# A change to a kernel

A Trainium2 kernel in raw Bass. Each change is traced through the code before it is run; then its result is given, and at the end why.

## The inputs

From the reference program:

~~~python
D_MODEL = 2048
BATCH = 1
SEQ = 256
DEPTH = 2
N_META = 16
N_A = DEPTH // 2
N_B = DEPTH - N_A
HG_KDIM = 128
HG_HEADS = D_MODEL // HG_KDIM
HG_FDIM = HG_HEADS * HG_KDIM
HG_VDIM = D_MODEL // HG_HEADS
CHUNK = 64
FOX_HEADS = 16
FOX_HDIM = D_MODEL // FOX_HEADS
Q_BLOCK = 128
EPS = 1e-6
MASK_VALUE = -1e30
DEPTH_2 = 1
D_MIX = D_MODEL
CONV_CH = D_MIX // 2
HEAD_DIM = 64
N_Q_HEADS = (D_MIX - CONV_CH) // HEAD_DIM
N_KV_HEADS = 2
GQA_GROUP = N_Q_HEADS // N_KV_HEADS
ATTN_CH = N_Q_HEADS * HEAD_DIM
KV_CH = N_KV_HEADS * HEAD_DIM
IN_COLS = 2 * CONV_CH + ATTN_CH + 2 * KV_CH
CONV_K = 31
WINDOW = 128
BLOCK = 128
ROT_DIM = HEAD_DIM // 4
ROPE_THETA = 500000.0
N_KEYS = 128
N_EXPERTS = N_KEYS * N_KEYS
PEER_HEADS = 8
PEER_KEY_DIM = 256
PEER_HALF = PEER_KEY_DIM // 2
PEER_TOPK = 16
PEER_CHUNK = 128
_drawn_inputs = setup_inputs
def setup_inputs(seed=0):
    out = dict(first_inputs(seed))
    for name, value in second_inputs(seed + 1).items():
        if name != "x":
            out[name + "_2"] = value
    return out
def setup_inputs(seed=0):
    import zlib
    import numpy as np
    out = dict(_drawn_inputs(seed))
    spreads = {}
    factors = {'gamma_lb': 3.989,
     'a_out_norm': 2.921,
     'kv_norm': 5.494,
     'fox_b_f': 3.08,
     'fox_k_norm': 7.097,
     'b_norm': 5.394,
     'b_q_norm': 7.122,
     'norm1_g_2': 9.299,
     'conv_ln_g_2': 28.96,
     'conv_ln_b_2': 30.04,
     'q_norm_g_2': 31.841,
     'k_norm_g_2': 32.836,
     'attn_sinks_2': 57.656,
     'norm2_g_2': 21.488,
     'b_in_2': 8.0,
     'conv_dw_b_2': 8.0}
    for name, (base, spread) in spreads.items():
        noise = np.random.default_rng([zlib.crc32(name.encode()), seed]).standard_normal(out[name].shape)
        drawn = base * np.exp(spread * noise) if base else spread * noise
        out[name] = __import__('jax').numpy.asarray(drawn.astype(out[name].dtype))
    for name, factor in factors.items():
        out[name] = (out[name] * factor).astype(out[name].dtype)
    return out
~~~

## The kernel

This version passes the check below. Parts that the changes do not touch are left out, as marked.

~~~python
from contextlib import ExitStack
import numpy as np
import concourse.bass as bass
from concourse import mybir
ALU = mybir.AluOpType
ACT = mybir.ActivationFunctionType
F32 = mybir.dt.float32
F32R = mybir.dt.float32r
BF16 = mybir.dt.bfloat16
U32 = mybir.dt.uint32
I32 = mybir.dt.int32
AX_X = mybir.AxisListType.X
P = 128
D = 2048
KT = D // P
META = 16
SEQ = 256
L = META + SEQ
HEADS = 16
# ... lines 20 to 59 left out
for _name, _n in (("a_norm", KT), ("gamma0", KT), ("gamma1", KT), ("a_out_norm", HEADS), ("kv_norm", KT),
# ... lines 61 to 68 left out
for _name, _n in (("ident", P), ("ones", P), ("iota", SUBKEYS),
                  ("onehot", HEADS), ("freq", 1), ("eps", 1), ("one", 1)):
# ... lines 71 to 74 left out
TAB_H = MASK_H + L
# ... lines 76 to 78 left out
def constants():
    c = np.zeros((P, N_CONSTS), np.float32)
# ... lines 81 to 85 left out
    put("ones", 1.0)
    rot = np.zeros((P, P), np.float32)
    freq = np.zeros((P, 1), np.float32)
# ... lines 89 to 95 left out
    reset = np.ones(L, np.float32)
# ... lines 97 to 99 left out
    onehot = np.zeros((P, HEADS), np.float32)
# ... lines 101 to 103 left out
    put("eps", EPS)
    put("one", 1.0)
    m = np.zeros((P, TAB_H + MASK_F + TAB_S), np.float32)
# ... lines 107 to 112 left out
    k1, k2 = np.arange(META + P)[None, :], np.arange(L)[None, :]
# ... lines 114 to 128 left out
def within(i, n):
    return not static(i) or 0 <= i < n
# ... lines 131 to 133 left out
    def link(self, ins):
        ins.then_inc(self.sem, 1)
        self.n += 1
        self.eng.wait_ge(self.sem, self.base + self.n)
# ... lines 138 to 158 left out
    def next(self):
        t = Tile.__new__(Tile)
        t.k = T_CONV if static(self.n) and self.n == T_WOUT - 1 else self.k + 1
        t.q = (self.q + 1) % 4
        t.m = self.m + (self.q == 3)
        t.n = self.n + 1
        return t
def build(nc, hT_in, params_in, consts_in, masks_in, pos_in, keys_in, w_in, u_in, v_in, out):
    with ExitStack() as ctx:
        def sem(name):
            return ctx.enter_context(nc.semaphore(name))
        def tensor(stack, name, shape, dt=F32, **kw):
            return stack.enter_context(nc.sbuf_tensor(name, shape, dt, **kw))
        params = tensor(ctx, "params", [P, N_PARAMS])
        consts = tensor(ctx, "consts", [P, N_CONSTS])
        rinv = tensor(ctx, "rinv", [P, L])
        root = tensor(ctx, "root", [P, L])
# ... lines 176 to 178 left out
        with ExitStack() as st:
            e.coef_hi = tensor(st, "e_coef_hi", [P, 2, SEQ], F32R)
        with ExitStack() as st:
            e.rest = tensor(st, "e_rest", [P, 2, SEQ])
        sq2 = tensor(ctx, "sq2", [P, 2, L])
        with ExitStack() as st:
            wlo = tensor(st, "wlo", [P, 4, D], F32R)
        raw = tensor(ctx, "raw", [P, 4, D])
        zt = tensor(ctx, "zeros", [P, P], F32R)
        token = tensor(ctx, "token", [P, 24])
        whi = tensor(ctx, "whi", [P, 4, D // 2], F32R)
        hT = tensor(ctx, "hT", [P, KT, L])
        with ExitStack() as st:
            xn1 = tensor(st, "xn1", [P, KT, SEQ])
        xb = (tensor(ctx, "xb_hi", [P, KT, L], F32R), tensor(ctx, "xb_lo", [P, KT, L], F32R))
        innermost = ExitStack()
        xa = (tensor(innermost, "xa_hi", [P, KT, L], F32R), tensor(innermost, "xa_lo", [P, KT, L], F32R))
        bank = [ctx.enter_context(nc.psum_tensor(f"bank{i}", [P, 512], F32)) for i in range(4)]
        bank_pair = [ctx.enter_context(nc.psum_tensor(f"banks{i}", [P, 2, 512], F32)) for i in (4, 6)]
        bank += [pair[:, i, :] for pair in bank_pair for i in range(2)]
        g = Named()
        with ExitStack() as st:
            (g.qr, g.fr, g.vr, g.zr, g.qs, g.fg, g.kk, g.zs, g.sq_q, g.sq_f, g.sq_z, g.logf, g.cum, g.dmid, g.dlast,
             g.e_mid, g.e_nmid, g.e_cum, g.e_last, g.qi, g.ki, g.qe, g.ks, g.osq, g.lnv, g.rn, g.on, g.mm) = (
                tensor(st, "g_" + name, [P, L]) for name in ("qr", "fr", "vr", "zr", "qs", "fg", "kk", "zs", "sq_q",
                                                             "sq_f", "sq_z", "logf", "cum", "dmid", "dlast", "e_mid",
                                                             "e_nmid", "e_cum", "e_last", "qi", "ki", "qe", "ks",
                                                             "osq", "lnv", "rn", "on", "mm"))
            g.v = tensor(st, "g_v", [P, 3, P])
            g.kst = tensor(st, "g_kst", [P, 3, P])
            g.att = tensor(st, "g_att", [P, MASK_H])
# ... lines 210 to 215 left out
        with ExitStack() as st:
            f.kT = tensor(st, "f_kT", [P, HEADS, L])
            f.vT = tensor(st, "f_vT", [P, HEADS, L])
            f.LF = tensor(st, "f_LF", [P, SEQ])
            f.LA = tensor(st, "f_LA", [P, SEQ])
            f.RA = tensor(st, "f_RA", [P, L])
# ... lines 222 to 224 left out
            with ExitStack() as s2:
                (f.kr, f.ksq, f.lnv, f.rn) = (
                    tensor(s2, "fk_" + name, [P, L]) for name in ("kr", "ksq", "lnv", "rn"))
                (f.fx, f.fa, f.fl, f.fF, f.ones) = (
                    tensor(s2, "ff_" + name, [HEADS, L]) for name in ("fx", "fa", "fl", "fF", "ones"))
            with ExitStack() as s2:
                (f.qr, f.qn, f.zr, f.zz, f.mm) = (
                    tensor(s2, "fq_" + name, [P, SEQ]) for name in ("qr", "qn", "zr", "zz", "mm"))
                f.qsq, f.zsig, f.qrn = sq2[:, 0, 0:SEQ], sq2[:, 1, 0:SEQ], root[:, 0:SEQ]
                f.vs = tensor(s2, "f_vs", [P, L])
# ... lines 235 to 239 left out
        with ExitStack() as st:
            (c.gr, c.ar, c.sg, c.kr, c.vr, c.v1, c.k1, c.qr, c.q1, c.qsq, c.qrn, c.qn, c.qf, c.t1,
             c.half, c.cos, c.sin, c.rstd, c.ksq, c.krn) = (
                tensor(st, "c_" + name, [P, SEQ]) for name in ("gr", "ar", "sg", "kr", "vr", "v1", "k1",
# ... lines 244 to 263 left out
        e.slots = tensor(ctx, "e_slots", [P, 2, SEQ, 2], BF16)
        e.slot_gate = root[:, 0:SEQ]
        e.gates = tensor(ctx, "e_gates", [P, 3, SEQ, 2], BF16)
        e.iota = tensor(ctx, "e_iota", [P, SUBKEYS], BF16)
# ... lines 268 to 276 left out
        with ExitStack() as st:
            st.enter_context(nc.sbuf_tensor("e_skip", [P, SPREAD_BYTES + N_ACT * SEQ], F32))
            e.coef = tensor(st, "e_coef", [P, SEG, SEQ])
        r = Named()
        with ExitStack() as st:
            st.enter_context(nc.sbuf_tensor("r_skip", [P, SPREAD_BYTES + N_ACT * SEQ + EARLY * SEQ], F32))
# ... lines 283 to 299 left out
        def par(name, j=0, n=1, rows=P):
            at = PARAMS[name][0]
            return params[0:rows, bass.ds(at + j, n)]
        def con(name, rows=P):
            at, n = CONSTS[name]
            return consts[0:rows, at:at + n]
        token_at = {nc.scalar: 0, nc.vector: 0, nc.gpsimd: 0}
        def lone(eng):
            token_at[eng] = (token_at[eng] + 1) % 8
            k = 8 * list(token_at).index(eng) + token_at[eng]
            if eng is nc.scalar:
                eng.activation(token[:, k:k + 1], con("one"), ACT.Copy)
# ... lines 312 to 330 left out
        halves_done = sem("halves_done")
        evacuated = sem("evacuated")
# ... lines 333 to 337 left out
        root_done = sem("root_done")
        rinv_done = sem("rinv_done")
# ... lines 340 to 342 left out
        preset = sem("preset")
# ... lines 344 to 346 left out
        def split_hi(act, t):
            act.wait_ge(w_loaded[t.q], 16 * t.m + 16)
            for half in range(2):
                need(act, halves_done, 2 * t.n + half - 3 if not static(t.n) or t.n not in RESUMED else 2 * T_CONV)
                act.activation(whi[:, (2 * t.q + half) % 4, :], raw[:, t.q, half * 1024:(half + 1) * 1024],
                               ACT.Copy).then_inc(w_hi_done, 1)
        def split_lo(eng, t, half):
            eng.wait_ge(w_hi_done, 2 * t.k + half + 1)
            slot, at = (2 * t.q + half) % 4, slice(half * 1024, (half + 1) * 1024)
            eng.tensor_tensor(wlo[:, t.q, at], raw[:, t.q, at], whi[:, slot, :].bitcast(F32),
                              ALU.subtract).then_inc(w_lo_done[half], 1)
        def project(te, t, x, cols, skipped=0, ps=None, halves=(0, 1), counts=(1, 1)):
# ... lines 359 to 374 left out
        def project_fp32(te, t, x, n, pieces=range(KT)):
# ... lines 376 to 388 left out
        SUM = bank[2]
# ... lines 390 to 392 left out
        OUT = ((T_AOUT, xb, cols_all, "kv_norm", xa, 1), (T_BOUT, xa, cols_q, "norm1", xn1, 3),
               (T_WOUT, xa, cols_q, "norm2", xb, 4))
# ... lines 395 to 397 left out
        def out_tensor(te, ch, spec):
# ... lines 399 to 411 left out
            te.matmul(SUM[:, 0:n], con("ones"), root[:, 0:n], start=True, stop=True).then_inc(sum_done, 1)
# ... lines 413 to 417 left out
        def out_scalar(act, ch, spec):
            base, _, cols, gain, y, _ = spec
            n = cols.stop - cols.start
            def body(i):
                for s in range(4):
                    j, t = out_steps(base, i, s)
                    if splits_next(base, j) and not split_before(base, j):
                        split_hi(act, t.next())
                    if within(j - 1, KT):
                        act.wait_ge(evacuated, t.n)
                        lone(act)
                        if base == T_BOUT:
                            act.activation(at3(y, j - 1), at3(hT, j - 1, cols), ACT.Copy, scale=par(gain, j - 1))\
                                .then_inc(xn1_done, 1)
                        else:
                            act.activation(at3(y[0], j - 1, slice(0, n)), at3(hT, j - 1, cols), ACT.Copy,
                                           scale=par(gain, j - 1)).then_inc(x_hi_done, 1)
                        need(act, sq_added, ADDED_BEFORE[base] + j - 2)
                        lone(act)
                        act.activation(one3(sq2[:, (s - 1) % 2, 0:n]), at3(hT, j - 1, cols), ACT.Square)\
# ... lines 438 to 442 left out
            act.activation(root[:, 0:n], SUM[:, 0:n], ACT.Sqrt, bias=con("eps"), scale=1.0 / D)\
# ... lines 444 to 446 left out
        def out_vector(ve, ch, spec, halves):
            base, _, cols, gain, y, nroot = spec
            n = cols.stop - cols.start
            def body(i):
                for s in range(4):
# ... lines 452 to 456 left out
                    if splits_next(base, j) and not split_before(base, j):
                        for half in halves:
                            split_lo(ve, t.next(), half)
                    if within(j - 1, KT) and base != T_BOUT:
                        ve.wait_ge(x_hi_done, SPLITS[base] + j)
                        ve.scalar_tensor_tensor(at3(y[1], j - 1, slice(0, n)), at3(hT, j - 1, cols),
                                                par(gain, j - 1), at3(y[0], j - 1, slice(0, n)).bitcast(F32),
# ... lines 464 to 477 left out
            ve.reciprocal(rinv[:, 0:n], root[:, 0:n]).then_inc(rinv_done, 1)
        ROOT_AFTER = {T_AOUT: 2, T_BOUT: 3, T_WOUT: 4}
        def out_pool(po, ch, spec, halves):
            base = spec[0]
            def body(i):
                for s in range(4):
                    if splits_next(base, 4 * i + s) and not split_before(base, 4 * i + s):
                        for half in halves:
                            split_lo(po, Tile(base, i, s).next(), half)
            ch.run(body, 0, 3, 1)
        zeros_l = zt[:]
        masks_f, masks_c, masks_r = sem("masks_f"), sem("masks_c"), sem("masks_r")
        gates_done = sem("gates_done")
        fg_done = sem("fg_done")
        logf_done = sem("logf_done")
        cum_done = sem("cum_done")
        exps_done = sem("exps_done")
        factors_done = sem("factors_done")
# ... lines 496 to 504 left out
        o_done = sem("o_done")
        osq_done = sem("osq_done")
        osum_done = sem("osum_done")
        orn_done = sem("orn_done")
        m_done = sem("m_done")
        mhi_done = x_hi_done
        B_VT, B_KT, B_AT, B_DS, B_O = bank[3], bank[4], bank[5], bank[6], bank[7]
        tok = [slice(META, META + P), slice(META + P, L)]
        def span(c_):
            if c_ == 0:
                return slice(0, META), slice(0, META), 2
            c1 = c_ - 1
            return (slice(META + CH * c1, META + CH * (c1 + 1)), slice(CH * (c1 % 2), CH * (c1 % 2) + CH), c1 // 2)
        def att_cols(c_):
            return slice(P, P + META) if c_ == 0 else slice(CH * ((c_ - 1) // 2), CH * ((c_ - 1) // 2) + CH)
        IN_ALL = 16 * 2
        def hgrn_tensor(te, ch):
            te.wait_ge(inputs_in, IN_ALL)
            def squares(k):
                for kk in range(4):
                    last = te.matmul(SUM[:, 0:L], con("ones"), sqi[:, 4 * k + kk, :], start=(k + kk == 0),
                                     stop=(k + kk == 6))
                return last
            def first_tile(t):
# ... lines 529 to 531 left out
                project(te, t, xa, cols_all, halves=(0,))
# ... lines 533 to 535 left out
                project(te, t, xa, cols_all, halves=(1,))
# ... lines 537 to 539 left out
                squares(3).then_inc(sum_done, 1)
            def body(h):
                t = [Tile(T_HGRN, h, s) for s in range(4)]
                p = h - 1
                if static(h) and h == 0:
# ... lines 545 to 553 stand in the diff
                    for n, cs in enumerate(tok):
                        te.transpose(B_VT[:, n * P:(n + 1) * P], g.vr[:, cs], con("ident"))
                    te.transpose(B_VT[0:META, 2 * P:3 * P], g.vr[:, 0:META], con("ident")).then_inc(vT_done, 1)
                if within(h, HEADS):
                    project(te, t[1], xa, cols_all)
                if within(p, HEADS):
                    te.wait_ge(factors_done, h)
                    need(te, kst_done, p)
                    te.transpose(B_KT[:, 0:P], g.ks[:, tok[0]], con("ident"))
                    te.transpose(B_KT[0:CH, P:2 * P], g.ks[:, META + P:META + P + CH], con("ident"))
                    te.transpose(B_KT[0:META, 2 * P:3 * P], g.ks[:, 0:META], con("ident")).then_inc(kT_done, 1)
                    need(te, masked_done, p)
                    for c_ in range(NCH + 1):
# ... lines 567 to 572 stand in the diff
                    te.wait_ge(kst_done, h)
                    te.wait_ge(v_done, h)
# ... lines 575 to 581 stand in the diff
                            if c_ < NCH:
                                ds = te.matmul(B_DS[:, c_ * P:(c_ + 1) * P], g.kst[rows, n, :], g.v[rows, n, :],
# ... lines 584 to 590 stand in the diff
                            te.wait_ge(lower_rows, h)
                if within(h, HEADS):
                    project(te, t[3], xa, cols_all)
                if within(p, HEADS):
                    te.wait_ge(states_done, h)
                    for c_ in range(1, NCH + 1):
                        cs, _, _ = span(c_)
                        last = te.matmul(B_O[:, cs], g.state[:, c_ - 1, :], g.qe[:, cs], start=False,
                                         stop=(c_ == NCH))
                    last.then_inc(o_done, 1)
            ch.run(body, 2, HEADS, 2)
        def hgrn_scalar(act, ch):
            act.wait_ge(inputs_in, IN_ALL)
            for k in range(4):
                act.wait_ge(hT_loaded[k], 16)
                for kk in range(4 * k, 4 * k + 4):
                    act.activation(xa[0][:, kk, :], hT[:, kk, :], ACT.Copy, scale=par("a_norm", kk))\
                        .then_inc(x_hi_done, 1)
                if k == 1:
                    split_hi(act, Tile(T_HGRN, 0, 0))
            for k in range(2, 4):
                act.activation(sqi[:, 4 * k:4 * k + 4, :], hT[:, 4 * k:4 * k + 4, :], ACT.Square)\
                    .then_inc(sq_done, 2)
            split_hi(act, Tile(T_HGRN, 0, 1))
            act.wait_ge(preset, 2)
            act.activation(g.tmp[:, 0:2, :], g.tmp[:, 2:4, :], ACT.Exp).then_inc(act_chain, 1)
            ch.n += 1
            act.wait_ge(sum_done, 1)
            act.activation(root[:], SUM[:, 0:L], ACT.Sqrt, bias=con("eps"), scale=1.0 / D).then_inc(root_done, 1)
            def body(h):
                t = [Tile(T_HGRN, h, s) for s in range(4)]
# ... lines 622 to 630 stand in the diff
                    act.activation(g.sq_q[:], g.qr[:], ACT.Sigmoid)
# ... lines 632 to 637 stand in the diff
                    act.wait_ge(vT_done, h)
                    act.activation(g.v[:, 0:2, :], B_VT[:, 0:2 * P].rearrange("p (a b) -> p a b", a=2), ACT.Copy)
                    act.activation(g.v[0:META, 2, :], B_VT[0:META, 2 * P:3 * P], ACT.Copy).then_inc(v_done, 1)
                    act.wait_ge(cum_done, h)
                    act.activation(g.e_mid[:], g.dmid[:], ACT.Exp)
# ... lines 643 to 652 stand in the diff
                    act.wait_ge(kT_done, h)
                    act.activation(g.kst[:, 0, :], B_KT[:, 0:P], ACT.Copy)
# ... lines 655 to 665 stand in the diff
        def hgrn_vector(ve, ch):
            ve.memset(zt[:].bitcast(F32), 0.0).then_inc(preset, 1)
            ve.memset(g.att[:], 0.0)
            ve.wait_ge(inputs_in, IN_ALL)
            ch.link(ve.tensor_tensor(g.tmp[:, 0, :], par("gamma0", 0, KT), par("gamma1", 0, KT), ALU.max))
            ve.tensor_tensor(g.tmp[:, 2, :], par("gamma0", 0, KT), g.tmp[:, 0, :], ALU.subtract)
            ve.tensor_tensor(g.tmp[:, 3, :], par("gamma1", 0, KT), g.tmp[:, 0, :], ALU.subtract).then_inc(preset, 1)
            def square(k):
                ve.wait_ge(hT_loaded[k], 16)
                ve.tensor_tensor(sqi[:, 4 * k:4 * k + 4, :], hT[:, 4 * k:4 * k + 4, :], hT[:, 4 * k:4 * k + 4, :],
                                 ALU.mult).then_inc(first_sq, 1)
            square(0)
            for k in range(KT):
                if k == 8:
                    split_lo(ve, Tile(T_HGRN, 0, 0), 0)
                    square(1)
                ve.wait_ge(x_hi_done, k + 1)
                ve.scalar_tensor_tensor(xa[1][:, k, :], hT[:, k, :], par("a_norm", k), xa[0][:, k, :].bitcast(F32),
                                        ALU.mult, ALU.subtract).then_inc(x_split, 1)
            split_lo(ve, Tile(T_HGRN, 0, 1), 0)
# ... lines 686 to 693 left out
            def evac(t, dst):
                landed(ve, t)
                ve.tensor_tensor(dst[:], proj_ps(t, L), rinv[:], ALU.mult).then_inc(evacuated, 1)
            def body(h):
                t = [Tile(T_HGRN, h, s) for s in range(4)]
                p = h - 1
                if within(p, HEADS):
                    evac(Tile(T_HGRN, p, 3), g.zr)
                if within(h, HEADS) and not (static(h) and h == 0):
                    split_lo(ve, t[0].next(), 0)
# ... lines 704 to 720 left out
                if within(h, HEADS):
                    evac(t[0], g.qr)
                    split_lo(ve, t[1].next(), 0)
                if within(p, HEADS):
                    ve.wait_ge(exps_done, h)
                    ve.tensor_tensor(g.ks[:], g.kk[:], g.e_last[:], ALU.mult)
# ... lines 727 to 737 stand in the diff
                if within(p, HEADS):
                    ve.wait_ge(att_done, h)
                    lone(ve)
                    ve.copy_predicated(g.att[:, 0:P], g.mask[:, 0:P].bitcast(U32), B_AT[:, 0:P])
# ... lines 742 to 755 stand in the diff
                    for c_ in range(1, NCH):
                        end = META + CH * c_ - 1
                        ins = ve.scalar_tensor_tensor(g.state[:, c_, :], g.state[:, c_ - 1, :],
                                                      g.e_cum[:, end:end + 1], B_DS[:, c_ * P:(c_ + 1) * P],
                                                      ALU.mult, ALU.add)
                        if c_ < NCH - 1:
# ... lines 762 to 764 left out
        def hgrn_pool(po, ch):
            split_lo(po, Tile(T_HGRN, 0, 0), 1)
            def body(h):
                for s in range(4):
                    split_lo(po, Tile(T_HGRN, h, s).next(), 1)
# ... lines 770 to 776 left out
        def kv_tensor(te, ch):
            def body(i):
                for u in range(2):
                    h = 2 * i + u
                    if within(h, HEADS):
                        project(te, Tile(T_KV, i, 2 * u), xa, cols_all)
                        project(te, Tile(T_KV, i, 2 * u + 1), xa, cols_all)
# ... lines 784 to 787 left out
                        te.matmul(SUM[:, 0:L], con("ones"), f.ksq[:], start=True, stop=True).then_inc(ksum_done, 1)
            ch.run(body, 0, HEADS // 2, 0)
            project(te, Tile(T_FORGET, 0, 0), xa, cols_all)
        def kv_scalar(act, ch):
            def body(i):
                for u in range(2):
                    h = 2 * i + u
                    tk, tv = Tile(T_KV, i, 2 * u), Tile(T_KV, i, 2 * u + 1)
                    if within(h, HEADS):
                        split_hi(act, tk.next())
                    if within(h - 1, HEADS):
                        act.wait_ge(ksum_done, h)
                        ch.link(act.activation(f.lnv[:], SUM[:, 0:L], ACT.Ln, bias=con("eps"), scale=1.0 / P))
                        act.activation(f.rn[:], f.lnv[:], ACT.Exp, scale=-0.5).then_inc(krn_done, 1)
                    if within(h, HEADS):
                        lone(act)
                        act.activation(at3(xb[0], h), at3(hT, h), ACT.Copy, scale=par("b_norm", h))\
                            .then_inc(x_hi_done, 1)
                        split_hi(act, tv.next())
                        act.wait_ge(evacuated, tk.n + 1)
                        act.activation(f.ksq[:], f.kr[:], ACT.Square).then_inc(ksq_done, 1)
# ... lines 809 to 811 left out
            split_hi(act, Tile(T_QZ, 0, 0))
            act.wait_ge(evacuated, T_FORGET + 1)
            ch.link(act.activation(f.fa[:], f.fx[:], ACT.Abs, bias=par("b_f", rows=HEADS)))
            ch.link(act.activation(f.fl[:], f.fa[:], ACT.Exp, scale=-1.0))
            act.activation(f.fa[:], f.fl[:], ACT.Ln, bias=con("one", HEADS)).then_inc(fpart, 1)
        def kv_vector(ve, ch):
            def body(i):
                for u in range(2):
                    h = 2 * i + u
                    tk, tv = Tile(T_KV, i, 2 * u), Tile(T_KV, i, 2 * u + 1)
                    if within(h - 1, HEADS):
                        pv_ = Tile(T_KV, i, 2 * u - 1)
                        landed(ve, pv_)
                        ve.tensor_tensor(at3(f.vT, h - 1), one3(proj_ps(pv_, L)), one3(rinv[:]), ALU.mult)\
                            .then_inc(evacuated, 1)
                    if within(h, HEADS):
                        split_lo(ve, tk.next(), 0)
                    if within(h - 1, HEADS):
                        ve.wait_ge(krn_done, h)
                        ve.scalar_tensor_tensor(at3(f.kT, h - 1), one3(f.kr[:]), par("k_norm", h - 1), one3(f.rn[:]),
                                                ALU.mult, ALU.mult).then_inc(kn_done, 1)
                    if within(h, HEADS):
                        landed(ve, tk)
                        need(ve, kn_done, h)
                        ve.tensor_tensor(f.kr[:], proj_ps(tk, L), rinv[:], ALU.mult).then_inc(evacuated, 1)
                        split_lo(ve, tv.next(), 0)
                        ve.wait_ge(x_hi_done, SPLITS[T_KV] + h + 1)
                        ve.scalar_tensor_tensor(at3(xb[1], h), at3(hT, h), par("b_norm", h),
# ... lines 840 to 843 left out
            ve.wait_ge(rinv_done, 1)
# ... lines 845 to 849 left out
            ve.tensor_tensor(f.fx[:], bank[tf.q % 2][0:HEADS, 0:L], rinv[0:HEADS, :], ALU.mult).then_inc(evacuated, 1)
            split_lo(ve, tf.next(), 0)
            ve.wait_ge(evacuated, T_FORGET + 1)
            ch.link(ve.tensor_scalar(f.fF[:], f.fx[:], par("b_f", rows=HEADS), 0.0, ALU.add, ALU.min))
# ... lines 854 to 857 left out
            ve.tensor_copy(f.LF[0:HEADS, :], f.fF[:, META:L])
            ve.memset(f.RA[0:HEADS, :], 1.0)
            ve.tensor_scalar(f.RA[32:32 + HEADS, :], f.fF[:], -1.0, None, ALU.mult)
            ve.tensor_scalar(f.qg[:], par("q_norm", 0, HEADS), float(P) ** -0.5, None, ALU.mult).then_inc(fpart, 1)
        con_row_ones = f.ones[:]
        def kv_pool(po, ch):
            po.memset(f.ones[:], 1.0).then_inc(ones_set, 1)
            def body(i):
                for s in range(4):
                    split_lo(po, Tile(T_KV, i, s).next(), 1)
            ch.run(body, 0, HEADS // 2, 0)
            split_lo(po, Tile(T_QZ, 0, 0), 1)
# ... lines 870 to 888 left out
        def qz_tensor(te, ch):
            te.wait_ge(fpart, 2)
            def body(i):
                for u in range(2):
# ... lines 893 to 913 left out
                    if within(h, HEADS):
# ... lines 915 to 917 left out
                        te.matmul(SUM[:, 0:SEQ], con("ones"), f.qsq, start=True, stop=True).then_inc(qsum_done, 1)
# ... lines 919 to 932 left out
        def qz_scalar(act, ch):
            def body(i):
                for u in range(2):
# ... lines 936 to 944 left out
                    if within(h - 1, HEADS):
                        act.wait_ge(qsum_done, h)
                        ch.link(act.activation(f.qrn, SUM[:, 0:SEQ], ACT.Ln, bias=con("eps"), scale=1.0 / P))
                        act.activation(f.qrn, f.qrn, ACT.Exp, scale=-0.5).then_inc(qrn_done, 1)
                    if within(h, HEADS):
                        split_hi(act, Tile(T_QZ, i, 2 * u + 1).next())
                        act.wait_ge(evacuated, Tile(T_QZ, i, 2 * u).n + 1)
                        act.activation(f.qsq, f.qr[:], ACT.Square).then_inc(qsq_done, 1)
# ... lines 953 to 965 left out
        def qz_vector(ve, ch):
            def body(i):
                for u in range(2):
# ... lines 969 to 994 left out
                    if within(h - 2, HEADS):
# ... lines 996 to 998 left out
                        ve.tensor_tensor(f.mm[:], B_FO[:, 0:SEQ], f.zz[:], ALU.mult).then_inc(fm_done, 1)
# ... lines 1000 to 1062 left out
        def conv_steps(ve, ch, i, u, first):
            j = 2 * i + u
            if first:
# ... lines 1066 to 1068 left out
                ve.tensor_copy(c.wt[:, 0:TAPS], par("conv_w", (j - 1) * TAPS, TAPS)).then_inc(wt_set, 1)
# ... lines 1070 to 1107 left out
        def conv_vector(ve, ch):
            ve.memset(c.hc[:], 0.0)
            ve.wait_ge(rinv_done, 2)
# ... lines 1111 to 1135 left out
        S = Named()
# ... lines 1137 to 1191 left out
        def swa_out(te, j):
# ... lines 1193 to 1195 left out
            else:
                te.wait_ge(x_split, x_count("att", j - 1))
# ... lines 1198 to 1274 left out
        def swa_scalar(act, ch):
            act.wait_ge(evacuated, T_SWK)
            act.wait_ge(hconv_done, CONV_T - 1)
            act.activation(c.sg[:], c.gr[:], ACT.Sigmoid, bias=par("b_in", 2 * CONV_T - 1)).then_inc(csig_done, 1)
# ... lines 1279 to 1284 left out
            act.activation(c.k1[:], c.kr[:], ACT.Identity, bias=par("b_in", 24)).then_inc(S.k_bias, 1)
# ... lines 1286 to 1288 left out
            act.activation(c.krn[:], c.krn[:], ACT.Exp, scale=-0.5).then_inc(S.k_rn, 1)
            act.wait_ge(evacuated, T_SWK + 2)
            act.activation(c.v1[:], c.vr[:], ACT.Identity, bias=par("b_in", 25)).then_inc(S.v_bias, 1)
            act.wait_ge(S.v_tr, 1)
            act.activation(c.v[:], PS_V.rearrange("p (a b) -> p a b", a=2), ACT.Copy).then_inc(S.v_copy, 1)
            for s in range(1, NQ + 2):
                j = s - 1
                if j < NQ:
# ... lines 1297 to 1300 left out
                    act.activation(c.q1[:], c.qr[:], ACT.Identity, bias=par("b_in", 16 + j)).then_inc(S.q_bias, 1)
                    if s > 1:
                        q_root(act, ch, j)
                if s == 1:
# ... lines 1305 to 1313 left out
                    act.activation(c.rstd[:], c.rstd[:], ACT.Exp, scale=-0.5).then_inc(S.rstd, 1)
                if s == 2:
                    act.wait_ge(S.scaled, 1)
                    for k in range(CONV_T):
                        ins = act.activation(c.side[:, k, :], c.cv[:, k, :], ACT.Sigmoid, bias=par("ln_b", k),
                                             scale=par("ln_g", k))
# ... lines 1320 to 1328 left out
                if s in CONV_PAIR_AT:
                    k = CONV_PAIR_AT[s]
                    act.wait_ge(S.cm, k // 2 + 1)
                    act.activation(xa[0][:, k:k + 2, 0:SEQ], c.cv[:, k:k + 2, :], ACT.Copy).then_inc(x_hi_done, 2)
                if s in (6, 7):
                    split_hi(act, Tile(T_WOUT, 0, s - 6))
                if 0 <= j:
                    act.wait_ge(S.o, j + 1)
                    act.activation(xa[0][:, CONV_T + j, 0:SEQ], PS_O, ACT.Copy).then_inc(x_hi_done, 1)
                j = s - 1
                if j < NQ:
                    act.wait_ge(S.mx, j + 1)
                    need(act, S.tr, j)
                    for hh in range(2):
                        for n, cs in enumerate(BLOCKS):
                            act.activation(c.pr[:, hh, cs], PS_SC[:, hh, cs], ACT.Exp,
                                           bias=c.stat[:, hh, 2 + n:3 + n], accum_out=c.stat[:, hh, 4 + n:5 + n])
                    act.activation(c.stat[:, :, 6:8], c.stat[:, :, 12:14], ACT.Exp).then_inc(S.ex, 1)
        def q_root(act, ch, j):
            table_for(act, ACT.Ln)
            act.wait_ge(S.q_sum, j + 1)
            ch.link(act.activation(c.qrn[:], PS_SUM, ACT.Ln, bias=con("eps"), scale=1.0 / HD))
            act.activation(c.qrn[:], c.qrn[:], ACT.Exp, scale=-0.5).then_inc(S.q_rn, 1)
        def swa_vector(ve, ch):
            def lo_att(j):
                ve.wait_ge(x_hi_done, x_count("att", j))
                ve.tensor_tensor(xa[1][:, CONV_T + j, 0:SEQ], PS_O, xa[0][:, CONV_T + j, 0:SEQ].bitcast(F32),
                                 ALU.subtract).then_inc(x_split, 1)
            def lo_conv(k):
                ve.wait_ge(x_hi_done, x_count("conv", k))
                ve.tensor_tensor(xa[1][:, k:k + 2, 0:SEQ], c.cv[:, k:k + 2, :],
                                 xa[0][:, k:k + 2, 0:SEQ].bitcast(F32), ALU.subtract).then_inc(x_split, 2)
# ... lines 1361 to 1369 left out
            ch.link(ve.tensor_scalar(c.q1[:], c.q1[:], con("freq"), None, ALU.mult))
# ... lines 1371 to 1379 left out
            ve.tensor_copy(c.eye[:], con("ident"))
            ve.tensor_copy(c.band[:], c.mask[:, 0:MASK_S]).then_inc(S.bands, 1)
            ve.tensor_scalar(c.nsink[:], par("sinks", 0, 16), -1.0, None, ALU.mult)
            ch.link(ve.tensor_scalar(c.wt[:, TAPS:TAPS + 1], par("swq_g"), HD ** -0.5, None, ALU.mult))
            conv_steps(ve, ch, CONV_T // 2, 0, False)
            landed(ve, Tile(T_SWV, 0, 0))
            ve.tensor_tensor(c.vr[:], proj_ps(Tile(T_SWV, 0, 0), SEQ), rinv[:, 0:SEQ], ALU.mult).then_inc(evacuated, 1)
            ve.wait_ge(S.k_rn, 1)
            ve.scalar_tensor_tensor(c.kn[:], c.k1[:], par("swk_g"), c.krn[:], ALU.mult, ALU.mult)\
# ... lines 1389 to 1394 left out
            for s in range(1, NQ + 2):
# ... lines 1396 to 1406 left out
                if 0 <= j:
# ... lines 1408 to 1410 left out
                    for hh in range(2):
                        for n, cs in enumerate(BLOCKS):
                            last = ve.tensor_scalar(c.pr[:, hh, cs], c.pr[:, hh, cs], c.stat[:, hh, 10 + n:11 + n],
# ... lines 1414 to 1421 left out
                if s in CONV_PAIR_AT:
                    k = CONV_PAIR_AT[s]
                    ve.wait_ge(S.csig, k // 2 + 1)
                    for kk in (k, k + 1):
                        last = ve.tensor_scalar(c.cv[:, kk, :], c.cv[:, kk, :], par("ln_g", kk), par("ln_b", kk),
# ... lines 1427 to 1440 left out
                if j < NQ:
# ... lines 1442 to 1445 left out
                    ve.tensor_tensor(c.stat[:, :, 12:14], c.stat[:, :, 2:4], both(par("sinks", 0, 16), j), ALU.add)\
# ... lines 1447 to 1455 left out
        def swa_pool(po, ch):
            side_sum(po, CONV_T)
            for tile in range(2):
                for half in range(2):
                    split_lo(po, Tile(T_WOUT, 0, tile), half)
# ... lines 1461 to 1468 left out
        kept = sem("kept")
        def route_tile(i, s):
            return Tile(T_PEERQ, i, s, TURN)
        def route_ps(q):
            return bank[R_BANKS[q]][:, 0:SEQ]
# ... lines 1474 to 1480 stand in the diff
                    t, p = route_tile(i, s), s % HEAD
                    project(te, t, xb, slice(0, SEQ), skipped=2, ps=route_ps(t.q))
                    if p - 1 in KEY_AT:
                        w = KEY_AT.index(p - 1)
                        j = 2 * head_of(i, s) + w
# ... lines 1486 to 1497 left out
        def route_scalar(act, ch):
            def body(i):
                for s in range(TURN):
                    split_hi(act, route_tile(i, s).next())
# ... lines 1502 to 1506 left out
            for j in range(UP_FIRST[0]):
                split_hi(act, Tile(T_U[0], j // 4, j % 4).next())
# ... lines 1509 to 1511 left out
            act.activation(e.gate[:], e.gate[:], ACT.Exp).then_inc(R.soft, 1)
        def route_vector(ve, ch):
# ... lines 1514 to 1558 left out
            def body(i):
                for s in range(TURN):
                    t, h, p = route_tile(i, s), head_of(i, s), s % HEAD
                    later = not static(i) or i or s >= HEAD
                    split_lo(ve, t.next(), 0)
# ... lines 1564 to 1571 left out
                    if p == 2:
                        sub_top(h, 0)
                    if p == 3 and later:
                        gather(h - 1, 1)
                    if p == 4:
                        sub_top(h, 1)
                    if p == 5:
                        candidates()
            ve.tensor_copy(e.iota[:], con("iota"))
            ve.wait_ge(w_lo_done[0], T_PEERQ + 1 - NATIVE)
            ch.run(body, 1, 4, 0)
            split_lo(ve, Tile(T_U[0], 0, 0).next(), 0)
            evacuate(Tile(T_U[0] - 1, 0, 0), PEER_HEADS - 1, HEAD - 1)
            positions()
            split_lo(ve, Tile(T_U[0], 0, 1).next(), 0)
            gather(PEER_HEADS - 1, 0)
            split_lo(ve, Tile(T_U[0], 0, 2).next(), 0)
# ... lines 1589 to 1604 left out
        def top8(ve, ch, src, val, idx, tile=None):
# ... lines 1606 to 1622 left out
        def route_pool(po, ch):
            def body(i):
                for s in range(TURN):
                    split_lo(po, route_tile(i, s).next(), 1)
# ... lines 1627 to 1634 left out
        def slots_tensor(te, ch):
            te.wait_ge(R.soft, 3)
            te.wait_ge(R.top, 16)
            for w, src in enumerate((e.e1, e.e2, e.gate)):
                for n in range(GROUPS):
                    last = te.transpose(bank[3 + w // 2][:, (w % 2 * GROUPS + n) * P:(w % 2 * GROUPS + n + 1) * P],
                                        src[:, n, :], con("ident"))
# ... lines 1642 to 1973 left out
        def _(te):
            ch = Chain(te, pool_chain)
            te.wait_ge(preset, 1)
# ... lines 1977 to 2112 left out
~~~

## The check

Each version is built for the chip and then run in the instruction-level simulator with its race detector on. The run must end, and the outputs must be finite and agree with the reference within bounds. A version can fail by a data race, a semaphore race, a deadlock, NaN or inf, wrong values, a read of memory that it has not written, or a refusal by the build. The simulator fills memory that was never written with NaN and refuses most reads of bytes that still belong to an earlier tile.

## Change 1, to the kernel above

~~~diff
--- before.py
+++ after.py
@@ -545,9 +545,6 @@
                     first_tile(t[0])
                 elif within(h, HEADS):
                     project(te, t[0], xa, cols_all)
-                if within(h - 2, HEADS):
-                    te.wait_ge(osq_done, h - 1)
-                    te.matmul(SUM[:, 0:L], con("ones"), g.osq[:], start=True, stop=True).then_inc(osum_done, 1)
                 if within(p, HEADS):
                     te.wait_ge(evacuated, 4 * p + 3)
                     need(te, v_done, p)
@@ -567,6 +564,9 @@
                         cs, rows, _ = span(c_)
                         last = te.matmul(B_AT[rows, att_cols(c_)], g.ki[:, cs], g.qi[:, cs], start=True, stop=True)
                     last.then_inc(att_done, 1)
+                if within(h - 2, HEADS):
+                    te.wait_ge(osq_done, h - 1)
+                    te.matmul(SUM[:, 0:L], con("ones"), g.osq[:], start=True, stop=True).then_inc(osum_done, 1)
                 if within(h, HEADS):
                     project(te, t[2], xa, cols_all)
                 if within(p, HEADS):
@@ -575,7 +575,6 @@
                     need(te, states_done, p)
                     te.wait_ge(masked_done, h)
                     need(te, m_done, p)
-                    te.matmul(B_O[:, 0:L], zeros_l, xa[0][:, 0, :], start=True, stop=False)
                     for chs in ((0, 1, 3), (2, 4)):
                         for c_ in chs:
                             cs, rows, n = span(c_)
@@ -584,7 +583,7 @@
                                                start=True, stop=True)
                                 if c_ == 2:
                                     ds.then_inc(ds_done, 1)
-                            last = te.matmul(B_O[:, cs], g.v[rows, n, :], g.att[rows, att_cols(c_)], start=False,
+                            last = te.matmul(B_O[:, cs], g.v[rows, n, :], g.att[rows, att_cols(c_)], start=(c_ == 0),
                                              stop=False)
                         if chs[0] == 0:
                             last.then_inc(lower_rows, 1)
@@ -622,9 +621,6 @@
                 p = h - 1
                 if within(h, HEADS) and not (static(h) and h == 0):
                     split_hi(act, t[0].next())
-                if within(h - 2, HEADS):
-                    act.wait_ge(o_done, h - 1)
-                    act.activation(g.osq[:], B_O[:, 0:L], ACT.Square).then_inc(osq_done, 1)
                 if within(p, HEADS):
                     act.wait_ge(evacuated, 4 * p + 4)
                     act.activation(g.sq_f[:], g.fr[:], ACT.Sigmoid).then_inc(gates_done, 1)
@@ -632,6 +628,9 @@
                     act.activation(g.sq_z[:], g.zr[:], ACT.Sigmoid).then_inc(gates_done, 1)
                     act.wait_ge(fg_done, h)
                     act.activation(g.logf[:], g.fg[:], ACT.Ln).then_inc(logf_done, 1)
+                if within(h - 2, HEADS):
+                    act.wait_ge(o_done, h - 1)
+                    act.activation(g.osq[:], B_O[:, 0:L], ACT.Square).then_inc(osq_done, 1)
                 if within(h, HEADS):
                     split_hi(act, t[1].next())
                 if within(p, HEADS):
@@ -643,10 +642,6 @@
                     act.activation(g.e_nmid[:], g.dmid[:], ACT.Exp, scale=-1.0)
                     act.activation(g.e_cum[:], g.cum[:], ACT.Exp)
                     act.activation(g.e_last[:], g.dlast[:], ACT.Exp, scale=-1.0).then_inc(exps_done, 1)
-                if within(h - 2, HEADS):
-                    act.wait_ge(osum_done, h - 1)
-                    ch.link(act.activation(g.lnv[:], SUM[:, 0:L], ACT.Ln, bias=con("eps"), scale=1.0 / P))
-                    act.activation(g.rn[:], g.lnv[:], ACT.Exp, scale=-0.5).then_inc(orn_done, 1)
                 if within(h, HEADS):
                     split_hi(act, t[2].next())
                 if within(p, HEADS):
@@ -655,11 +650,15 @@
                     act.activation(g.kst[0:CH, 1, :], B_KT[0:CH, P:2 * P], ACT.Copy)
                     act.activation(g.kst[0:META, 2, :], B_KT[0:META, 2 * P:3 * P], ACT.Copy).then_inc(kst_done, 1)
                 if within(h - 2, HEADS):
+                    act.wait_ge(osum_done, h - 1)
+                    ch.link(act.activation(g.lnv[:], SUM[:, 0:L], ACT.Ln, bias=con("eps"), scale=1.0 / P))
+                    act.activation(g.rn[:], g.lnv[:], ACT.Exp, scale=-0.5).then_inc(orn_done, 1)
+                if within(h, HEADS):
+                    split_hi(act, t[3].next())
+                if within(h - 2, HEADS):
                     act.wait_ge(m_done, h - 1)
                     lone(act)
                     act.activation(at3(xb[0], h - 2), one3(g.mm[:]), ACT.Copy).then_inc(mhi_done, 1)
-                if within(h, HEADS):
-                    split_hi(act, t[3].next())
             ch.run(body, 2, HEADS, 2)
         def chunks(ap):
             return ap[:, META:L].rearrange("p (c t) -> p c t", t=CH)
@@ -727,11 +726,6 @@
                     ve.tensor_tensor(g.ki[:], g.kk[:], g.e_nmid[:], ALU.mult)
                     ve.tensor_tensor(g.qi[:], g.qs[:], g.e_mid[:], ALU.mult)
                     ve.tensor_tensor(g.qe[:], g.qs[:], g.e_cum[:], ALU.mult).then_inc(factors_done, 1)
-                if within(h - 2, HEADS):
-                    ve.wait_ge(orn_done, h - 1)
-                    ch.link(ve.scalar_tensor_tensor(g.on[:], B_O[:, 0:L], par("a_out_norm", h - 2), g.rn[:],
-                                                    ALU.mult, ALU.mult))
-                    ve.tensor_tensor(g.mm[:], g.on[:], g.zs[:], ALU.mult).then_inc(m_done, 1)
                 if within(h, HEADS):
                     evac(t[1], g.fr)
                     split_lo(ve, t[2].next(), 0)
@@ -742,14 +736,19 @@
                     ve.copy_predicated(g.att[0:META, P:MASK_H], g.mask[0:META, P:MASK_H].bitcast(U32),
                                        B_AT[0:META, P:MASK_H]).then_inc(masked_done, 1)
                 if within(h - 2, HEADS):
+                    ve.wait_ge(orn_done, h - 1)
+                    ch.link(ve.scalar_tensor_tensor(g.on[:], B_O[:, 0:L], par("a_out_norm", h - 2), g.rn[:],
+                                                    ALU.mult, ALU.mult))
+                    ve.tensor_tensor(g.mm[:], g.on[:], g.zs[:], ALU.mult).then_inc(m_done, 1)
+                if within(h, HEADS):
+                    evac(t[2], g.vr)
+                    split_lo(ve, t[3].next(), 0)
+                if within(h - 2, HEADS):
                     ve.wait_ge(mhi_done, 16 + h - 1)
                     ve.tensor_tensor(at3(xb[1], h - 2), one3(g.mm[:]), at3(xb[0], h - 2).bitcast(F32),
                                      ALU.subtract).then_inc(x_split, 1)
                 if within(p, HEADS):
                     ve.tensor_tensor(g.zs[:], g.zr[:], g.sq_z[:], ALU.mult)
-                if within(h, HEADS):
-                    evac(t[2], g.vr)
-                    split_lo(ve, t[3].next(), 0)
                 if within(p, HEADS):
                     ve.wait_ge(ds_done, h)
                     ch.link(ve.tensor_copy(g.state[:, 0, :], B_DS[:, 0:P]))
@@ -1474,7 +1473,6 @@
         def head_of(i, s):
             return 2 * i + s // HEAD
         def route_tensor(te, ch):
-            te.wait_ge(rinv_done, 3)
             te.wait_ge(evacuated, T_PEERQ)
             def body(i):
                 for s in range(TURN):
~~~

### Trace

1. The diff in order.
- hgrn_tensor: the SUM (bank 2) matmul on g.osq moves from after `project(te, t[0]…)` to after att_done. The zero matmul into B_O (bank 7) goes, and the c_=0 matmul gets start=True.
- hgrn_scalar: the osq Square moves after logf. The Ln/Exp pair (g.lnv, g.rn, orn_done) moves after kst_done. `split_hi(t[3].next())` moves ahead of the m_done wait.
- hgrn_vector: g.on/g.mm move after masked_done. evac(t[2]) and its split move ahead of the xb[1] write.
- route_tensor: `te.wait_ge(rinv_done, 3)` is gone.

2. Does B_O start clean? The c_ order is 0,1,3 then 2,4. At c_=0, `g.v[rows, n, :]` gives 128 output partitions on columns 0:16. The Trainium skill (PSUM) says a first_mm write clears the bits of the whole 2 KiB bank on every quadrant written. So chunks 1,3,2,4 (columns 16:80, 144:208, 80:144, 208:272) find clear bits and overwrite, and the state matmuls with start=False add. All 272 columns are covered. The B_DS start=True matmuls between them hit bank 6, so they clear nothing in bank 7.

3. Row tiles on one bank: chunks 0,1,3 use lower rows, while 2,4 use rows 64:128. `te.wait_ge(lower_rows, h)` still separates the sets. The removed matmul carried no wait or increment of its own.

4. Deadlock, middle trip h=5, p=4. Scalar: split tile 1; sigmoids and Ln after evacuated 20 and fg_done 5; o_done 4 was raised in trip 4; osq_done 4. Tensor after project t[1]: factors_done 5, att_done 5, then osq_done 4, which needs only scalar work ahead of split_hi(t[1].next()). Is factors_done blocked by osum? No: it needs exps_done 5, and Ln/Exp for osum now come later.

5. Scalar goes on: kT_done 5 gives kst_done 5, then osum_done 4 gives orn_done 4. Vector has already evacuated t[1] and masked, then orn_done 4 gives m_done 4. Tensor's project t[2] needs the split from before the mask, and not evac(t[2]). Its `need(te, m_done, p)` asks for 4, raised this trip after an osum issued earlier on tensor. No cycle.

6. Split of the next tile: vector after evac(t[2]) waits for w_hi of `t[3].next()`. With n=4h+3+1, split_hi needs halves_done up to tile n-2, which is t[2]; that projection is ahead of the B_O block. Scalar issues this split before waiting for m_done, which vector already raised. Vector then waits for mhi. No circular wait.

7. Ends: h=0 and 1 skip the h-2 blocks, and need m_done 0 is trivial. h=2 uses o_done 1, osq_done 1, osum_done 1, m_done 1. h=16 handles p=15 and head 14. h=17 has only head 15: o_done 16, osq, osum, orn, m_done 16, mhi, all raised in order.

8. Overwrites. B_O: the next write waits for m_done, behind osq, osum, orn and the g.on read by its link. SUM: the tensor write waits for osq_done, which scalar issues after the previous Ln was linked. g.osq: scalar met osum_done last trip. g.rn: scalar met m_done last trip. g.mm: vector met mhi_done last trip. g.zs: mm for h-2 still precedes the zs write for p, with vector's mhi_done wait between them, which scalar raises after m_done. g.vr: evac(t[2]) still follows the exps_done wait, which scalar raises after vT_done.

9. Counts: the evacuated order zr, t0, t1, t2 is unchanged, and `16 + h - 1` still counts the same x_hi increments. x_split has its same producer.

10. Route: rinv_done is also raised by hgrn_vector's preamble or only by the three outputs; either way value 3 concerns root and rinv after SUM is read. Tensor uses neither rinv nor root in the printed route code. Could a route bank be bank 2, still read by the Sqrt of out_scalar? R_BANKS and the rest of project are left out. Tiles after the first get w_hi from route_scalar, issued behind that Sqrt on ScalarE, which is strict FIFO. Only the first tile's bank could collide, if it were bank 2; `evacuated, T_PEERQ` covers the ordinary projection banks. No printed line shows the collision.

11. Weighing: the HGRN reorder closes at every wait. The riskiest new access in it is chunks 1 to 4 written on cleared bits, closed by `start=(c_ == 0)` coming first in the bank. The residual doubt is a data race on SUM through the removed rinv wait, which the printed lines do not establish. The forecast is a pass.

Verdict before the run: it passes the check (chance of passing: 77 in 100).

### Result

The version failed with a data race.

~~~text
RaceCondition: Single-core race (core 0)
READ(rinv) without proper synchronization with prior op WRITE(rinv) which is DVE instruction #1434, but this READ is only synchronized with DVE instructions through #1433.
Prior Instruction I-17841 : DVE Reciprocal wait:S[root_done]>=4 out=[dt.float32@rinv_set:[[272, 128], [1, 256]]] in=[dt.float32@root_set:[[272, 128], [1, 256]]]  update:S[rinv_done]++1
Current Instruction I-17849 : DVE TensorTensor wait:S[halves_done]>=408 out=[dt.float32@r_qT_set:[[256, 128], [1, 256]]] in=[dt.float32@banks6_set:[[1024, 128], [1, 256]], dt.float32@rinv_set:[[272, 128], [1, 256]]] op=AluOpType.mult  update:S[evacuated]++1
~~~

## Trying a fix

The message names VectorE's third-output `ve.reciprocal(rinv[:, 0:n], root[:, 0:n])`, instruction #1434, waiting for root_done 4. The current TensorTensor, also on VectorE, reads rinv and banks6, writes r_qT, waits only for halves_done 408 and is ordered through #1433. It is likely the first routing evacuation. Queue order does not make that read safe. Deleting `te.wait_ge(rinv_done, 3)` set this off: TensorE had waited for the reciprocal before projecting, so halves_done carried its completion back to VectorE. Step 10 asked whether TensorE uses rinv, not whether VectorE does. VectorE needs its own wait for count 3 before routing evacuates. `kv_vector` and `conv_vector` already wait for counts 1 and 2. Putting it in `route_vector` keeps TensorE's early start; restoring the deleted line would give that up.

~~~diff
--- before.py
+++ after.py
@@ -1578,4 +1578,5 @@
             ve.tensor_copy(e.iota[:], con("iota"))
             ve.wait_ge(w_lo_done[0], T_PEERQ + 1 - NATIVE)
+            ve.wait_ge(rinv_done, 3)
             ch.run(body, 1, 4, 0)
             split_lo(ve, Tile(T_U[0], 0, 0).next(), 0)
~~~

The reciprocal raises rinv_done to 3 earlier in VectorE's own queue and needs nothing from routing, so the new wait cannot close a cycle, and every evacuation in the body follows it. No count changes. The remaining risk is another access that the TensorE wait had ordered, such as SUM against the last Sqrt; the first routing tile uses banks6 and later splits follow that Sqrt. The HGRN reorder had already run before this message, so a pass is likely. Chance of passing: 88 in 100.

The patched version passed the check.

The run confirms that a wait on VectorE for the third reciprocal removes the reported race and that no other fault follows; the patched version was not run on a chip. The patch cures the fault: the wait stands on the engine that writes and reads `rinv`, ahead of the routing loop. TensorE's route matmuls stay free of the removed wait, so no part of the change is given up.

## Why change 1 failed

The Trainium skill's VectorE page gives the rule: program order on Vector does not make a read after a write safe. Before the change, TensorE's wait and its matmuls' increments supplied that order.

On a chip the harm is doubtful: the same page reports that one intervening Vector operation removed the stale read, and `ve.tensor_copy(e.iota[:], con("iota"))` stands between. That measurement covers other operations; this pair was not run on a chip.

The trace in hindsight. Step 10 went wrong. It said "Tensor uses neither rinv nor root in the printed route code" and then looked only for a bank collision on SUM. It assumed that a wait protects only the engine that executes it. The printed evacuations, such as `ve.tensor_tensor(dst[:], proj_ps(t, L), rinv[:], ALU.mult)`, show that projections are scaled by `rinv`, so Vector's own reads had to be followed too. In the printed part of route_vector the only wait ahead of the loop in the failing version is `ve.wait_ge(w_lo_done[0], T_PEERQ + 1 - NATIVE)`, and it does not cover the reciprocal. The code of the routing evacuation itself is left out; its operands are known from the message.

Step 10 also left open who raises rinv_done. One reciprocal for each of the three `OUT` entries would bring it to 1, 2 and 3, and `ROOT_AFTER` gives 4 for `T_WOUT`, which fits `root_done>=4` in the message. Step 11 named a race on SUM as the residual doubt; the race was on `rinv`. The runs do not contradict the HGRN steps 2 to 9, and the patched version keeps that reordering.

To carry over. When a wait is removed from one engine, list every access, on that engine and on the others, that it ordered directly or through later semaphores, including a Vector write followed by a Vector read of the same buffer.
